# A change to a kernel

A Trainium2 kernel in Tile for eight cores. Each change is traced through the code before it is run; then its result is given, and at the end why.

## The inputs

From the reference program:

~~~python
D_MODEL = 1024
BATCH = 1
SEQ = 512
DEPTH = 2
N_A = DEPTH // 2
N_B = DEPTH - N_A
MIX_W = D_MODEL
MEM_W = D_MODEL
IN_W = MIX_W + MEM_W
POOL_WINDOWS = (2, 4, 8, 16)
N_POOL = len(POOL_WINDOWS)
POOL_C = MIX_W // N_POOL
DIFF_HEADS = 4
DIFF_HD = 128
DIFF_VD = 2 * DIFF_HD
Q_BLOCK = 128
SUBLN_EPS = 1e-5
ROPE_THETA = 500000.0
ROT_DIM = DIFF_HD // 4
N_MEM = 256
MEM_HEADS = 4
MEM_HD = MEM_W // MEM_HEADS
D_FF = ((8 * D_MODEL // 3 + 255) // 256) * 256
NORM_EPS = 1e-6
kernel_name = "yoco_pool_diffattn_memory_block"
_drawn_inputs = setup_float32
def setup_float32(seed: int = 0) -> dict:
    key = jax.random.key(0)
    ks = jax.random.split(key, 24)
    f32 = jnp.float32
    def nrm(k, shape, fan_in):
        return jax.random.normal(k, shape, f32) * (fan_in ** -0.5)
    def gain(k, shape):
        return 1.0 + 0.02 * jax.random.normal(k, shape, f32)
    return {
        "x": jax.random.normal(ks[0], (BATCH, SEQ, D_MODEL), f32),
        "mem": jax.random.normal(ks[1], (BATCH, N_MEM, D_MODEL), f32),
        "w_in": nrm(ks[2], (DEPTH, D_MODEL, IN_W), D_MODEL),
        "w_out": nrm(ks[3], (DEPTH, IN_W, D_MODEL), IN_W),
        "g_mix": gain(ks[4], (DEPTH, D_MODEL)),
        "g_ffn": gain(ks[5], (DEPTH, D_MODEL)),
        "w_gate": nrm(ks[6], (DEPTH, D_MODEL, D_FF), D_MODEL),
        "w_up": nrm(ks[7], (DEPTH, D_MODEL, D_FF), D_MODEL),
        "w_down": nrm(ks[8], (DEPTH, D_FF, D_MODEL), D_FF),
        "g_mem": gain(ks[9], (DEPTH, D_MODEL)),
        "w_mem_kv": nrm(ks[10], (DEPTH, D_MODEL, 2 * MEM_W), D_MODEL),
        "pool_w": nrm(ks[11], (N_A, N_POOL, POOL_C, POOL_C), POOL_C),
        "pool_scale": 1.0 + 0.1 * jax.random.normal(ks[12], (N_A, MIX_W), f32),
        "g_kv": gain(ks[13], (D_MODEL,)),
        "w_kv": nrm(ks[14], (D_MODEL, DIFF_HEADS * 2 * DIFF_HD + DIFF_HEADS * DIFF_VD), D_MODEL),
        "lam_q1": 0.1 * jax.random.normal(ks[15], (N_B, DIFF_HD), f32),
        "lam_k1": 0.1 * jax.random.normal(ks[16], (N_B, DIFF_HD), f32),
        "lam_q2": 0.1 * jax.random.normal(ks[17], (N_B, DIFF_HD), f32),
        "lam_k2": 0.1 * jax.random.normal(ks[18], (N_B, DIFF_HD), f32),
        "g_subln": gain(ks[19], (N_B, DIFF_VD)),
        "g_final": gain(ks[20], (D_MODEL,)),
    }
def setup_float32(seed=0):
    import zlib
    import numpy as np
    out = dict(_drawn_inputs(seed))
    spreads = {}
    factors = {'g_mix': 3.506,
     'g_ffn': 2.816,
     'g_mem': 8.0,
     'g_kv': 4.97,
     'g_subln': 8.0,
     'g_final': 2.945}
    for name, (base, spread) in spreads.items():
        noise = np.random.default_rng([zlib.crc32(name.encode()), seed]).standard_normal(out[name].shape)
        drawn = base * np.exp(spread * noise) if base else spread * noise
        out[name] = __import__('jax').numpy.asarray(drawn.astype(out[name].dtype))
    for name, factor in factors.items():
        out[name] = (out[name] * factor).astype(out[name].dtype)
    return out
def setup_inputs():
    return {k: jnp.asarray(v).astype(jnp.bfloat16) for k, v in setup_float32(0).items()}
~~~

## The kernel

This version passes the check below. Parts that the changes do not touch are left out, as marked.

~~~python
import math
import ml_dtypes
import numpy as np
import concourse.bass as bass
from concourse import mybir
BF = mybir.dt.bfloat16
F32 = mybir.dt.float32
HF = mybir.dt.float16
ACTF = mybir.ActivationFunctionType
OP = mybir.AluOpType
AX = mybir.AxisListType
GROUPS = [list(range(8))]
EIGHT = ("core_a", "core_b", "hbm")
FOUR = ("core_a", "core_b")
NEG = -1.0e30
LAM_INIT = 0.8 - 0.6 * math.exp(-0.3)
FT = ((0, 128), (128, 128), (256, 96))
def input_shard_spec():
    return {
        "w_gate": (None, None, EIGHT),
        "w_up": (None, None, EIGHT),
        "w_down": (None, EIGHT, None),
        "pool_w": (None, FOUR, None, None),
        "pool_scale": (None, FOUR),
    }
def _const_shared():
# ... lines 27 to 32 left out
    for r in range(8):
        for p in range(16):
            c[r * 16 + p, 128 + (r % 2) * 16 + p] = 1.0
            c[r * 16 + p, 160 + p] = 1.0
            for ch in range(4):
                for q in range(2):
                    c[r * 16 + p, 336 + (ch * 2 + q) * 128 + ch * 32 + q * 16 + p] = 1.0
    return c.astype(ml_dtypes.bfloat16)
def _const_quad():
    i = np.arange(128)
    return (((i[:, None] % 32) == (i[None, :] % 32)) / 1024.0).astype(np.float32)
def _const_core():
    out = np.zeros((8, 128, 768), np.float32)
    for pid in range(8):
        g, s = pid // 2, pid % 2
        w = 2 ** (g + 1)
        i = np.arange(128)[:, None]
        t = np.arange(128)[None, :]
        eye = (i == t).astype(np.float32)
        band = ((i <= t) & (i > t - w)).astype(np.float32)
        pd = band / w - eye
        pf = band / np.minimum(t + 1, w) - eye
        po = (i - 128 > t - w).astype(np.float32) / w
        out[pid, :, 0:128] = pf if s == 0 else pd
        out[pid, :, 128:256] = pd
        if s == 1:
            out[pid, 0:16, 256:384] = po[112:128]
        out[pid, 16:32, 384:512] = po[112:128]
        k = np.arange(256)[None, :]
        out[pid, :, 512:768] = np.where(k <= s * 128 + i, 0.0, NEG)
    return out.astype(ml_dtypes.bfloat16)
# ... lines 64 to 77 left out
def kernel(tc, ins, outs):
    nc = tc.nc
    out = outs[0]
    V, A, P, PE, SP = nc.vector, nc.scalar, nc.gpsimd, nc.tensor, nc.sync
# ... lines 82 to 84 left out
    d_shared = nc.inline_tensor(_const_shared(), name="c_shared")
    d_quad = nc.inline_tensor(_const_quad(), name="c_quad")
    d_core = nc.inline_tensor(_const_core(), name="c_core")
    d_rope = nc.inline_tensor(_const_rope(), name="c_rope")
    SYNC = mybir.DependencyInfo(mybir.DependencyClass.Sync, mybir.DependencyReason.DATA)
    ET = mybir.EngineType
    with tc.sbuf_pool(name="wts", bufs=1) as wp, tc.sbuf_pool(name="work", bufs=2) as kp, tc.psum_pool(
        name="ps", bufs=1
    ) as pp, tc.manual_schedule(engines={ET.PE, ET.Activation, ET.DVE, ET.Pool, ET.SP}):
# ... lines 94 to 96 left out
        def W(shape, dt, name):
            return cur["pool"].tile(shape, dt, name=name)
        def S1(shape, dt, name):
            return sp.tile(shape, dt, name=name)
        def mm(shape, name, dt=F32):
            return pp.tile(shape, dt, name=name, tag="mm", bufs=6)
        def hp(shape, name, dt=F32):
            return pp.tile(shape, dt, name=name, tag="hp", bufs=2)
        def gate(dma, after):
            if after is not None:
                tc.add_manual_dep(dma.ins, after.ins.name, SYNC, reason="pace bulk load")
        def kpd(ap):
            return ap.rearrange("(k p) d -> p k d", p=128)
        def bc(ap, n):
            return ap.unsqueeze(2).to_broadcast([ap.shape[0], ap.shape[1], n])
        def cols(t, src, j, after=None):
            gate(SP.dma_start(out=t[:, :, j * 256:(j + 1) * 256], in_=kpd(src[:, bass.ds(grp * 256 + j * 1024, 256)])), after)
        def rows(t, src, j, after=None):
            gate(SP.dma_start(out=t[:, 2 * j:2 * j + 2, :], in_=kpd(src[bass.ds(grp * 256 + j * 1024, 256), :])), after)
        x, mem = ins["x"], ins["mem"]
# ... lines 117 to 119 left out
        cs = W([128, 1360], BF, "cs")
        A.dma_start(out=cs[:, 0:336], in_=d_shared[:, 0:336])
# ... lines 122 to 127 left out
        vecs2 = W([28, 128], BF, "vecs2")
        for r0, nm in ((0, "g_mix"), (16, "g_mem")):
            SP.dma_start(out=vecs[r0:r0 + 16, :], in_=ins[nm][:, :].rearrange("l (k p) -> (l k) p", p=128))
        x_raw = S1([128, 2, 1024], BF, "x_raw")
# ... lines 132 to 134 left out
        w_in0 = S1([128, 8, 512], BF, "w_in0")
        cols(w_mkv0, ins["w_mem_kv"][0], 0)
        xh_raw = S1([32, 1024], BF, "xh_raw")
# ... lines 138 to 146 left out
        cc_t = W([128, 768], BF, "cc_t")
        SP.dma_start(out=cc_t[:], in_=d_core[bass.ds(pid, 1), :, :].rearrange("a p f -> (a p) f"))
        w_pool = S1([128, 2, 256], BF, "w_pool")
        SP.dma_start(out=w_pool[:], in_=kpd(ins["pool_w"][0, 0]))
        w_out0 = S1([128, 4, 1024], BF, "w_out0")
# ... lines 152 to 156 left out
        def ffn_tiles(l):
            return [W([128, 8, 352], BF, f"wg{l}"), W([128, 8, 352], BF, f"wu{l}"), W([128, 3, 1024], BF, f"wd{l}")]
        def load_col(w, i, src, after=None):
            gate(SP.dma_start(out=w[i][:], in_=kpd(src)), after)
        def load_d(w, l, after=None):
            gate(SP.dma_start(out=w[2][:, 0:2, :], in_=kpd(ins["w_down"][l, 0:256, :])), after)
            gate(SP.dma_start(out=w[2][0:96, 2, :], in_=ins["w_down"][l, 256:352, :]), after)
        w_mkv1 = W([128, 8, 512], BF, "w_mkv1")
# ... lines 165 to 168 left out
        ident = cs[:, 0:128]
# ... lines 170 to 176 left out
        quad = W([128, 128], F32, "quad")
        recv0 = [W([128, 1024], HF, f"recv0{h}") for h in range(2)]
# ... lines 179 to 182 left out
        fin_g = [W([128, 8, 256], BF, f"fin_g{h}") for h in range(2)]
        bufs = [t[:] for t in recv0 + recvf + recv1 + xgf + xg1 + fin_g]
        with tc.collective(replica_groups=GROUPS, shared_outs=bufs, sems=16) as cc:
            semq = list(cc.sems)
            def xchg(dst, src, **kw):
                sem = semq.pop(0)
                inc = cc.remote_dma_broadcast_einops(dst, src, remote_sem=sem, **kw)
                cc.wait_inc(sem, inc, acquire=[dst])
            def rstd_of(ss, n, eps, name):
                r = kp.tile([ss.shape[0], 1], F32, name=name)
                A.activation(r[:], ss, ACTF.Ln, bias=epst[eps][0:ss.shape[0], :], scale=1.0 / n)
                A.activation(r[:], r[:], ACTF.Exp, scale=-0.5)
                return r
            def row_ss(raw, rows, name, on_dve):
                sq = kp.tile([rows, 1024], BF, name="sqj" + ("v" if on_dve else "a"), bufs=1)
                ss = kp.tile([rows, 1], F32, name="ss_" + name, bufs=1)
                if on_dve:
                    V.scalar_tensor_tensor(sq[:], raw, 1.0, raw, OP.mult, OP.mult, accum_out=ss[:])
                else:
                    A.activation(sq[:], raw, ACTF.Square, accum_out=ss[:])
                return ss
            def row_scale(raw, r, rows):
                xn = kp.tile([rows, 1024], HF, name="xnj", tag="xnj", bufs=3)
                V.tensor_scalar(xn[:], raw, r[:], None, OP.mult)
                return xn
            def row_tr(xn, rows, name):
                tp = mm([128, 8, rows], name, HF)
                for k in range(8):
                    PE.transpose(tp[:, k, :], xn[:, k * 128:(k + 1) * 128], identh[0:rows, 0:rows])
                return tp
# ... lines 213 to 218 left out
            G_FFN = (gB[:, 0:8], gB[:, 8:16])
            G_KV = gB[:, 16:24]
            def evac(dst, tp, g, lo, hi, n):
                V.tensor_tensor(dst[:, lo:hi, :], tp[:, lo:hi, :], bc(g[:, lo:hi], n), op=OP.mult)
            def evac_act(dst, tp, g, lo, hi):
                for k in range(lo, hi):
                    A.activation(dst[:, k, :], tp[:, k, :], ACTF.Copy, scale=g[:, k:k + 1])
# ... lines 226 to 239 left out
            x0n = row_scale(x_raw[:, 0, :], rx0, 128)
            tx0 = row_tr(x0n, 128, "tx0")
            sx1 = row_ss(x_raw[:, 1, :], 128, "x1", False)
            rx1 = rstd_of(sx1[:], 1024.0, 1e-6, "rx1")
            evac(memT0[:, :, 128:256], tm1, G_MEM0, 0, 5, 128)
            evac_act(memT0[:, :, 128:256], tm1, G_MEM0, 5, 8)
            x1n = row_scale(x_raw[:, 1, :], rx1, 128)
            tx1 = row_tr(x1n, 128, "tx1")
            ssh = row_ss(xh_raw[:], 32, "xh", False)
            rh = rstd_of(ssh[:], 1024.0, 1e-6, "rh")
            evac(xT[:, :, 0:128], tx0, gA[:, 0:8], 0, 8, 128)
            evac(xT[:, :, 128:256], tx1, gA[:, 0:8], 0, 5, 128)
            evac_act(xT[:, :, 128:256], tx1, gA[:, 0:8], 5, 8)
            def mem_kv(mT, w, l):
                km = W([128, 2, 256], HF, f"km{l}")
                vm = W([128, 2, 256], HF, f"vm{l}")
                ps = mm([128, 2, 256], "kvps")
                for dt in range(2):
                    for k in range(8):
                        PE.matmul(ps[:, dt, :], lhsT=w[:, k, dt * 128:(dt + 1) * 128], rhs=mT[:, k, :], start=k == 0, stop=k == 7)
                A.copy(km[:], ps[:])
                yield km, vm
                ps = mm([128, 2, 256], "kvps")
                for mt in range(2):
                    for k in range(8):
                        PE.matmul(ps[:, mt, :], lhsT=mT[:, k, mt * 128:(mt + 1) * 128], rhs=w[:, k, 256:512], start=k == 0, stop=k == 7)
                A.copy(vm[:], ps[:])
                yield km, vm
            g = mem_kv(memT0, w_mkv0, 0)
            km0, vm0 = next(g)
            def softmax(sc, n, name):
                nmx = kp.tile([128, 1], F32, name="nmx_" + name)
                V.tensor_reduce(nmx[:], sc, AX.X, OP.max, negate=True)
                p = kp.tile([128, n], HF, name=f"p_{name}")
                l = kp.tile([128, 1], F32, name="l_" + name)
                A.activation(p[:], sc, ACTF.Exp, bias=nmx[:], accum_out=l[:])
                r = kp.tile([128, 1], F32, name="rl_" + name)
                V.reciprocal(r[:], l[:])
                return p, r
            def mem_attn(qT, km, vm, dst, name):
                sc = mm([128, 256], "msc")
                for dt in range(2):
                    PE.matmul(sc[:], lhsT=qT[:, dt, :], rhs=km[:, dt, :], start=dt == 0, stop=dt == 1)
                p, r = softmax(sc[:], 256, "m" + name)
                V.tensor_scalar(p[:], p[:], r[:], None, OP.mult)
                yield
                tp = mm([128, 2, 128], "mpt", HF)
                for mt in range(2):
                    PE.transpose(tp[:, mt, :], p[:, mt * 128:(mt + 1) * 128], identh[:])
                pT = kp.tile([128, 2, 128], HF, name="mpT")
                V.tensor_copy(pT[:], tp[:])
                yield
                o = mm([128, 2, 128], "mo")
                for dt in range(2):
                    for mt in range(2):
                        PE.matmul(o[:, dt, :], lhsT=vm[:, mt, dt * 128:(dt + 1) * 128], rhs=pT[:, mt, :], start=mt == 0, stop=mt == 1)
                A.copy(dst, o[:])
                yield
            def out_proj(mixT, w, dst):
                send = kp.tile([128, 1024], HF, name="send1")
                ps = [mm([128, 512], "ops") for _ in range(2)]
                def part(kts, first):
                    for n in range(2):
                        for i, kt in enumerate(kts):
                            mk["ops"] = PE.matmul(ps[n][:], lhsT=mixT[:, kt, :], rhs=w[:, kt, n * 512:(n + 1) * 512], start=first and i == 0, stop=not first and i == 1, skip_group_check=True)
                part((2, 3), True)
                yield
                part((0, 1), False)
                V.tensor_copy(send[:, 0:512], ps[0][:])
                A.copy(send[:, 512:1024], ps[1][:])
                xchg(dst[:], send[:], rearrange="R (S p) f -> S (R p) f")
                yield
            mk = {}
            mix0 = S1([128, 4, 256], HF, "mix0")
            u = S1([128, 2, 256], HF, "u")
            uh = S1([32, 256], HF, "uh")
            def q_tile(t):
                ps = mm([128, 2, 128], "qps")
                for dt in range(2):
                    for k in range(8):
                        PE.matmul(ps[:, dt, :], lhsT=w_in0[:, k, 256 + dt * 128:384 + dt * 128], rhs=xT[:, k, t * 128:(t + 1) * 128], start=k == 0, stop=k == 7)
                q = S1([128, 2, 128], HF, f"q0{t}")
                A.activation(q[:], ps[:], ACTF.Copy, scale=0.0625)
                return q
            def u_tile(t):
                ps = mm([128, 256], "ups")
                for k in range(8):
                    PE.matmul(ps[:], lhsT=xT[:, k, t * 128:(t + 1) * 128], rhs=w_in0[:, k, 0:256], start=k == 0, stop=k == 7)
                A.copy(u[:, t, :], ps[:])
            def pool_tile(t):
                pl = kp.tile([128, 2, 128], HF, name="pl")
                ps = mm([128, 2, 128], "plps")
                for ct in range(2):
                    c0 = ct * 128
                    PE.matmul(ps[:, ct, :], lhsT=u[:, t, c0:c0 + 128], rhs=cc_t[:, t * 128:(t + 1) * 128], start=True, stop=False)
                    PE.matmul(ps[:, ct, :], lhsT=uh[:, c0:c0 + 128], rhs=cc_t[0:32, 256 + t * 128:384 + t * 128], start=False, stop=True)
                V.tensor_copy(pl[:], ps[:])
                return pl
            def pool_out(t, pl):
                ps = mm([128, 2, 128], "yps")
                for et in range(2):
                    for ct in range(2):
                        PE.matmul(ps[:, et, :], lhsT=w_pool[:, ct, et * 128:(et + 1) * 128], rhs=pl[:, ct, :], start=ct == 0, stop=ct == 1)
                sl = slice(t * 128, (t + 1) * 128)
                A.activation(mix0[:, 0, sl], ps[:, 0, :], ACTF.Copy, scale=gB[:, 24:25])
                V.tensor_scalar(mix0[:, 1, sl], ps[:, 1, :], gB[:, 25:26], None, OP.mult)
            def mattn0(t, q):
                return mem_attn(q[:], km0, vm0, mix0[:, 2:4, t * 128:(t + 1) * 128], f"0{t}")
            q00 = q_tile(0)
            xhn = row_scale(xh_raw[:], rh, 32)
            txh = row_tr(xhn, 32, "txh")
            evac(memT1[:, :, 0:128], tm0, G_MEM1, 0, 8, 128)
            evac(xT[:, :, 256:288], txh, gA[:, 0:8], 0, 8, 32)
            next(g)
            evac(memT1[:, :, 128:256], tm1, G_MEM1, 0, 8, 128)
            ma0 = mattn0(0, q00)
            next(ma0)
            uhps = mm([32, 256], "uhps")
            for k in range(8):
                PE.matmul(uhps[:], lhsT=xT[:, k, 256:288], rhs=w_in0[:, k, 0:256], start=k == 0, stop=k == 7)
            A.copy(uh[:], uhps[:])
            vt2 = hp([128, 28], "vt2", BF)
            PE.transpose(vt2[:], vecs2[:], ident[0:28, 0:28])
            V.tensor_copy(gB[:], vt2[:])
            u_tile(0)
            next(ma0)
            q01 = q_tile(1)
            pl0 = pool_tile(0)
            next(ma0)
            pool_out(0, pl0)
            po0 = out_proj(mix0[:, :, 0:128], w_out0, recv0[0])
            next(po0)
            next(po0)
            ma1 = mattn0(1, q01)
            next(ma1)
            u_tile(1)
            g = mem_kv(memT1, w_mkv1, 1)
            next(g)
            next(ma1)
            pl1 = pool_tile(1)
            next(ma1)
            pool_out(1, pl1)
            po1 = out_proj(mix0[:, :, 128:256], w_out0, recv0[1])
            next(po1)
            def norm_part(hsrc, g, dst, keep=None):
                sq = kp.tile([128, 8, 32], BF, name="nsq")
                A.activation(sq[:], hsrc, ACTF.Square)
                hg = hsrc
                if g is not None:
                    hgt = kp.tile([128, 8, 32], F32, name="hg")
                    V.tensor_tensor(hgt[:], hsrc, bc(g, 32), op=OP.mult)
                    hg = hgt[:]
                if keep is not None:
                    V.tensor_copy(keep[:], hsrc)
                yield
                ss = hp([128, 32], "ss")
                for k in range(8):
                    PE.matmul(ss[:], lhsT=ones, rhs=sq[:, k, :], start=k == 0, stop=k == 7)
                r = kp.tile([128, 32], F32, name="nr")
                A.activation(r[:], ss[:], ACTF.Ln, bias=epst[1e-6][:])
                A.activation(r[:], r[:], ACTF.Exp, scale=-0.5)
                xn = kp.tile([128, 16, 8, 2], HF, name="nxn")
                V.tensor_tensor(
                    xn[:].rearrange("p t k q -> p k q t"),
                    hg.rearrange("p k (q t) -> p k q t", q=2),
                    r[:].rearrange("p (q t) -> p q t", q=2).unsqueeze(1).to_broadcast([128, 8, 2, 16]),
                    op=OP.mult,
                )
                xchg(dst[:], xn[:].rearrange("p t k q -> p (t k q)"), repeat="R p c -> S p R c")
                yield
            def toks(xg):
                return xg[:].rearrange("p r c -> p (r c)").rearrange("p (t k q) -> p k q t", k=8, q=2)
            h1 = [W([128, 8, 32], F32, f"h1{h}") for h in range(2)]
            def first_sum(h):
                ps = hp([128, 8, 32], "fs0")
                for k in range(8):
                    PE.matmul(ps[:, k, :], lhsT=xo[:, h, k * 128:(k + 1) * 128], rhs=ident[0:32, 0:32], start=k == 0, stop=False, skip_group_check=True)
                yield
                for k in range(8):
                    mk["fs", h] = PE.matmul(ps[:, k, :], lhsT=recv0[h][:, k * 128:(k + 1) * 128], rhs=sel4, start=False, stop=k == 7, skip_group_check=True)
                yield from norm_part(ps[:], G_FFN[0], xgf[h], keep=h1[h])
            def mix_sum(h, hold, hn):
                ps = hp([128, 8, 32], "msum")
                for k in range(8):
                    PE.matmul(ps[:, k, :], lhsT=recv1[h][:, k * 128:(k + 1) * 128], rhs=sel4, start=True, stop=True)
                V.tensor_tensor(hn[:], ps[:], hold[:], op=OP.add)
                yield from norm_part(hn[:], G_FFN[1], xgf[h])
            def ffn_sum(h, hold, hn):
                ps = hp([128, 8, 32], "fsum")
                for q in range(2):
                    for k in range(8):
                        PE.matmul(ps[:, k, q * 16:(q + 1) * 16], lhsT=recvf[h][:, q, k * 128:(k + 1) * 128], rhs=sel8, start=True, stop=True)
                V.tensor_tensor(hn[:], ps[:], hold[:], op=OP.add)
                yield from norm_part(hn[:], None, xg1[h])
            def ffn(h, w, split=False):
                wg, wu, wd = w
                act = kp.tile([128, 3, 256], BF, name="act")
                xv = toks(xgf[h])
                for i, (f0, fs) in enumerate(FT):
                    gu = mm([128, 2, 256], "gu")
                    for j, wj in enumerate((wg, wu)):
                        for k in range(8):
                            last = PE.matmul(gu[0:fs, j, :], lhsT=wj[:, k, f0:f0 + fs], rhs=xv[:, k], start=k == 0, stop=k == 7)
                    th = kp.tile([128, 256], F32, name="th")
                    A.activation(th[0:fs, :], gu[0:fs, 0, :], ACTF.Exp, scale=-1.0)
                    A.activation(th[0:fs, :], th[0:fs, :], ACTF.Ln, bias=1.0)
                    A.activation(th[0:fs, :], th[0:fs, :], ACTF.Exp, scale=-1.0)
                    tg = kp.tile([128, 256], F32, name="tg")
                    V.tensor_tensor(tg[0:fs, :], th[0:fs, :], gu[0:fs, 0, :], op=OP.mult)
                    V.tensor_tensor(act[0:fs, i, :], tg[0:fs, :], gu[0:fs, 1, :], op=OP.mult)
                    yield last
                send = kp.tile([128, 2, 1024], HF, name="sendf")
                dps = {}
                for q in range(2):
                    for n in range(2):
                        dps[q, n] = mm([128, 512], "dps")
                for i, (f0, fs) in enumerate(FT):
                    for q in range(2):
                        for n in range(2):
                            last = PE.matmul(dps[q, n][:], lhsT=act[0:fs, i, q * 128:(q + 1) * 128], rhs=wd[0:fs, i, n * 512:(n + 1) * 512], start=i == 0, stop=i == 2, skip_group_check=True)
                    if i == 1 and split:
                        yield last
                for q in range(2):
                    for n in range(2):
                        (V.tensor_copy if n == 0 else A.copy)(send[:, q, n * 512:(n + 1) * 512], dps[q, n][:])
                xchg(recvf[h][:], send[:], rearrange="R (S p) q f -> S (R p) q f")
                yield last
            f0, f1 = first_sum(0), first_sum(1)
            next(f0)
            next(f0)
            cols(w_mkv1, ins["w_mem_kv"][1], 1, mk["fs", 0])
            SP.dma_start(out=cs[:, 336:1360], in_=d_shared[:, 336:1360])
            SP.dma_start(out=quad[:], in_=d_quad[:, :])
            next(po1)
            next(f0)
            next(f1)
# ... lines 476 to 495 left out
            m0 = next(fa)
            load_d(ffn0, 0, m0)
            cols(w_kv, ins["w_kv"], 0, m0)
            cols(w_kv, ins["w_kv"], 1, m0)
            SP.dma_start(out=rope[:], in_=d_rope[bass.ds(pid, 1), :, :, :].rearrange("a p i t -> (a p) i t"))
            for j, nm in enumerate(("lam_q1", "lam_k1", "lam_q2", "lam_k2")):
                SP.dma_start(out=lamv[:, j, :], in_=ins[nm][0:1, :].to_broadcast([128, 128]))
            for c in range(4):
                SP.dma_start(out=gfin[c * 32:(c + 1) * 32, :], in_=ins["g_final"][c * 256:(c + 1) * 256].unsqueeze(0).to_broadcast([32, 256]))
            next(fa)
            next(fa)
            next(fb)
# ... lines 508 to 514 left out
            for k in range(4):
                V.tensor_scalar(w_kvh[:, k, :], w_kv[:, k, :], G_KV[:, k:k + 1], None, OP.mult)
            next(sa)
            next(fb)
            for k in range(4, 8):
                V.tensor_scalar(w_kvh[:, k, :], w_kv[:, k, :], G_KV[:, k:k + 1], None, OP.mult)
            next(sa)
            next(fb)
            m3 = next(fb)
            rows(w_out1, ins["w_out"][1], 1, m3)
            rows(w_out1, ins["w_out"][1], 0, m3)
            for k in range(8):
                V.tensor_scalar(w_inh[:, k, :], w_in1[:, k, :], G_MIX1[:, k:k + 1], None, OP.mult)
            prod = kp.tile([128, 2, 128], F32, name="prod", tag="hg")
# ... lines 529 to 538 left out
            def rope_apply(dst, n, col, name):
                rps = mm([32, 2, n], "rps")
                for c in range(2):
                    PE.matmul(rps[:, c, :], lhsT=perm, rhs=dst[:, c, :], start=True, stop=True)
                cosb = rope[:, 0, col:col + n].unsqueeze(1).to_broadcast([32, 2, n])
                sinb = rope[:, 1, col:col + n].unsqueeze(1).to_broadcast([32, 2, n])
                t1 = kp.tile([32, 2, n], HF, name="rt1" + name)
                t2 = kp.tile([32, 2, n], HF, name="rt2" + name)
                V.tensor_tensor(t1[:], dst[0:32], cosb, op=OP.mult)
                V.tensor_tensor(t2[:], rps[:], sinb, op=OP.mult)
                V.tensor_tensor(dst[0:32], t1[:], t2[:], op=OP.add)
            def mixer1(h):
# ... lines 551 to 554 left out
                mixT = kp.tile([128, 4, 128], HF, name="mixT")
                qd = kp.tile([128, 2, 128], HF, name="qd")
                qm = kp.tile([128, 2, 128], HF, name="qm")
                kps = mm([128, 2, 256], "kps")
                for c in range(2):
                    for k in range(8):
                        PE.matmul(kps[:, c, :], lhsT=w_kvh[:, k, c * 128:(c + 1) * 128], rhs=xv[:, k], start=k == 0, stop=k == 7)
                A.copy(kT[:, :, b:n], kps[:])
                yield "K"
                qps_ = mm([128, 4, 128], "qps1")
                def qmm(ms):
                    for m in ms:
                        for k in range(8):
                            mk["q", h] = PE.matmul(qps_[:, m, :], lhsT=w_inh[:, k, m * 128:(m + 1) * 128], rhs=xv[:, k, bass.ds(par, 1), :], start=k == 0, stop=k == 7)
# ... lines 569 to 577 left out
                def vmm(q):
                    for k in range(8):
                        PE.matmul(vps[:, q, :], lhsT=xv[:, k, q, :], rhs=w_kvh[:, k, 256:512], start=k == 0, stop=k == 7)
# ... lines 581 to 593 left out
                for c in range(2):
                    t = kp.tile([128, 1], F32, name=f"nmxd{c}")
                    V.tensor_reduce(t[:], scs[c], AX.X, OP.max, negate=True)
                    nm.append(t)
                for c in range(2):
                    pc = kp.tile([128, n], HF, name=f"pd{c}{h}", bufs=1)
                    lc = kp.tile([128, 1], F32, name=f"ld{c}")
# ... lines 601 to 603 left out
                r = [kp.tile([128, 1], F32, name=f"rd{c}") for c in range(2)]
                V.reciprocal(r[0][:], l[0][:])
                V.reciprocal(r[1][:], l[1][:])
                cf = kp.tile([128, 1], F32, name="cf")
# ... lines 608 to 615 left out
                aT = kp.tile([128, 4, 128], HF, name="aT")
# ... lines 617 to 622 left out
                osq = kp.tile([128, 256], BF, name="osq")
                oss = kp.tile([128, 1], F32, name="oss")
                A.activation(osq[:], o[:], ACTF.Square, scale=r[0][:], accum_out=oss[:])
                rs = rstd_of(oss[:], 256.0, 1e-5, "ors")
                on = kp.tile([128, 256], HF, name="on")
# ... lines 628 to 639 left out
                yield "ops"
            def run(gen, upto):
                while next(gen) != upto:
                    pass
            a, b = mixer1(0), mixer1(1)
            run(a, "K")
            next(sb)
            run(a, "Qm")
            next(sb)
            run(a, "sc")
            load_col(ffn1, 0, ins["w_gate"][1], mk["q", 0])
            load_col(ffn1, 1, ins["w_up"][1], mk["q", 0])
            load_d(ffn1, 1, mk["q", 0])
            run(b, "K")
            run(a, "dpt")
            run(b, "Qm")
            run(a, "pre")
            run(b, "Qd")
            run(a, "ops")
            run(b, "V1")
            run(b, "sc")
            sa = mix_sum(0, h2[0], h3[0])
            run(b, "mpt")
            next(sa)
            run(b, "dpt")
            next(sa)
            run(b, "pre")
            fa, fb = ffn(0, ffn1, split=True), ffn(1, ffn1, split=True)
            next(fa)
            run(b, "ops")
            next(fa)
            next(fa)
            sb = mix_sum(1, h2[1], h3[1])
            next(sb)
            next(fa)
            next(sb)
            next(fa)
            next(fb)
            next(fb)
            next(fb)
            next(fb)
            def final(h):
                hz = kp.tile([128, 8, 128], BF, name="hz")
                V.memset(hz[:], 0.0)
                for c in range(4):
                    V.tensor_copy(hz[:, 2 * c:2 * c + 2, c * 32:(c + 1) * 32], h3[h][:, 2 * c:2 * c + 2, :])
                fs = hp([128, 256], "fin")
                for k in range(8):
                    PE.matmul(fs[:, (k % 2) * 128:(k % 2) * 128 + 128], lhsT=hz[:, k, :], rhs=ident, start=k == 0, stop=False, skip_group_check=True)
                yield
                for q in range(2):
                    for c in range(4):
                        PE.matmul(fs[:], lhsT=selp[c * 2 + q], rhs=recvf[h][:, q, c * 256:(c + 1) * 256], start=False, stop=q == 1 and c == 3, skip_group_check=True)
                junk = kp.tile([128, 256], BF, name="osq")
                ss = kp.tile([128, 1], F32, name="fss")
                A.activation(junk[:], fs[:], ACTF.Square, accum_out=ss[:])
                sp_ = mm([128, 1], "fsp")
                PE.matmul(sp_[:], lhsT=quad[:], rhs=ss[:], start=True, stop=True)
                r = rstd_of(sp_[:], 1.0, 1e-6, "fr")
                fo = kp.tile([128, 256], BF, name="fo")
                V.scalar_tensor_tensor(fo[:], fs[:], r[:], gfin[:], OP.mult, OP.mult)
                xchg(fin_g[h][:], fo[:], repeat="R p c -> S p R c")
                ov = out[0, h * 256:(h + 1) * 256, :].rearrange("(q r p) (c f) -> c q p r f", q=2, p=16, c=4)
                for c in range(4):
                    for q in range(2):
                        i = c * 32 + q * 16
                        (SP if q == 0 else A).dma_start(out=ov[c, q], in_=fin_g[h][i:i + 16, :, :])
                yield
            e0, e1 = final(0), final(1)
            next(e0)
            next(e1)
            next(fb)
# ... lines 712 to 715 left out
~~~

## The check

Each version is built for the chip and then run in the instruction-level simulator with its race detector on. The run must end, and the outputs must be finite and agree with the reference within bounds. A version can fail by a data race, a semaphore race, a deadlock, NaN or inf, wrong values, a read of memory that it has not written, or a refusal by the build. The simulator fills memory that was never written with NaN and refuses most reads of bytes that still belong to an earlier tile. Tile gives a tile its slot at its first write; tiles of one tag take their slots in the order in which the code first writes them, while other ready work may be reordered; a deadlock over slots is found when the kernel is built.

## Change 1, to the kernel above

~~~diff
--- before.py
+++ after.py
@@ -36,11 +36,11 @@
             c[r * 16 + p, 160 + p] = 1.0
             for ch in range(4):
                 for q in range(2):
-                    c[r * 16 + p, 336 + (ch * 2 + q) * 128 + ch * 32 + q * 16 + p] = 1.0
+                    c[r * 16 + p, 336 + (ch * 2 + q) * 128 + (q * 16 + p) * 4 + ch] = 1.0
     return c.astype(ml_dtypes.bfloat16)
 def _const_quad():
     i = np.arange(128)
-    return (((i[:, None] % 32) == (i[None, :] % 32)) / 1024.0).astype(np.float32)
+    return (((i[:, None] // 4) == (i[None, :] // 4)) / 1024.0).astype(np.float32)
 def _const_core():
     out = np.zeros((8, 128, 768), np.float32)
     for pid in range(8):
@@ -239,17 +239,11 @@
             rx0 = rstd_of(sx0[:], 1024.0, 1e-6, "rx0")
             x0n = row_scale(x_raw[:, 0, :], rx0, 128)
             tx0 = row_tr(x0n, 128, "tx0")
-            sx1 = row_ss(x_raw[:, 1, :], 128, "x1", False)
-            rx1 = rstd_of(sx1[:], 1024.0, 1e-6, "rx1")
             evac(memT0[:, :, 128:256], tm1, G_MEM0, 0, 5, 128)
             evac_act(memT0[:, :, 128:256], tm1, G_MEM0, 5, 8)
-            x1n = row_scale(x_raw[:, 1, :], rx1, 128)
-            tx1 = row_tr(x1n, 128, "tx1")
+            evac(xT[:, :, 0:128], tx0, gA[:, 0:8], 0, 8, 128)
             ssh = row_ss(xh_raw[:], 32, "xh", False)
             rh = rstd_of(ssh[:], 1024.0, 1e-6, "rh")
-            evac(xT[:, :, 0:128], tx0, gA[:, 0:8], 0, 8, 128)
-            evac(xT[:, :, 128:256], tx1, gA[:, 0:8], 0, 5, 128)
-            evac_act(xT[:, :, 128:256], tx1, gA[:, 0:8], 5, 8)
             def mem_kv(mT, w, l):
                 km = W([128, 2, 256], HF, f"km{l}")
                 vm = W([128, 2, 256], HF, f"vm{l}")
@@ -295,92 +289,7 @@
                         PE.matmul(o[:, dt, :], lhsT=vm[:, mt, dt * 128:(dt + 1) * 128], rhs=pT[:, mt, :], start=mt == 0, stop=mt == 1)
                 A.copy(dst, o[:])
                 yield
-            def out_proj(mixT, w, dst):
-                send = kp.tile([128, 1024], HF, name="send1")
-                ps = [mm([128, 512], "ops") for _ in range(2)]
-                def part(kts, first):
-                    for n in range(2):
-                        for i, kt in enumerate(kts):
-                            mk["ops"] = PE.matmul(ps[n][:], lhsT=mixT[:, kt, :], rhs=w[:, kt, n * 512:(n + 1) * 512], start=first and i == 0, stop=not first and i == 1, skip_group_check=True)
-                part((2, 3), True)
-                yield
-                part((0, 1), False)
-                V.tensor_copy(send[:, 0:512], ps[0][:])
-                A.copy(send[:, 512:1024], ps[1][:])
-                xchg(dst[:], send[:], rearrange="R (S p) f -> S (R p) f")
-                yield
             mk = {}
-            mix0 = S1([128, 4, 256], HF, "mix0")
-            u = S1([128, 2, 256], HF, "u")
-            uh = S1([32, 256], HF, "uh")
-            def q_tile(t):
-                ps = mm([128, 2, 128], "qps")
-                for dt in range(2):
-                    for k in range(8):
-                        PE.matmul(ps[:, dt, :], lhsT=w_in0[:, k, 256 + dt * 128:384 + dt * 128], rhs=xT[:, k, t * 128:(t + 1) * 128], start=k == 0, stop=k == 7)
-                q = S1([128, 2, 128], HF, f"q0{t}")
-                A.activation(q[:], ps[:], ACTF.Copy, scale=0.0625)
-                return q
-            def u_tile(t):
-                ps = mm([128, 256], "ups")
-                for k in range(8):
-                    PE.matmul(ps[:], lhsT=xT[:, k, t * 128:(t + 1) * 128], rhs=w_in0[:, k, 0:256], start=k == 0, stop=k == 7)
-                A.copy(u[:, t, :], ps[:])
-            def pool_tile(t):
-                pl = kp.tile([128, 2, 128], HF, name="pl")
-                ps = mm([128, 2, 128], "plps")
-                for ct in range(2):
-                    c0 = ct * 128
-                    PE.matmul(ps[:, ct, :], lhsT=u[:, t, c0:c0 + 128], rhs=cc_t[:, t * 128:(t + 1) * 128], start=True, stop=False)
-                    PE.matmul(ps[:, ct, :], lhsT=uh[:, c0:c0 + 128], rhs=cc_t[0:32, 256 + t * 128:384 + t * 128], start=False, stop=True)
-                V.tensor_copy(pl[:], ps[:])
-                return pl
-            def pool_out(t, pl):
-                ps = mm([128, 2, 128], "yps")
-                for et in range(2):
-                    for ct in range(2):
-                        PE.matmul(ps[:, et, :], lhsT=w_pool[:, ct, et * 128:(et + 1) * 128], rhs=pl[:, ct, :], start=ct == 0, stop=ct == 1)
-                sl = slice(t * 128, (t + 1) * 128)
-                A.activation(mix0[:, 0, sl], ps[:, 0, :], ACTF.Copy, scale=gB[:, 24:25])
-                V.tensor_scalar(mix0[:, 1, sl], ps[:, 1, :], gB[:, 25:26], None, OP.mult)
-            def mattn0(t, q):
-                return mem_attn(q[:], km0, vm0, mix0[:, 2:4, t * 128:(t + 1) * 128], f"0{t}")
-            q00 = q_tile(0)
-            xhn = row_scale(xh_raw[:], rh, 32)
-            txh = row_tr(xhn, 32, "txh")
-            evac(memT1[:, :, 0:128], tm0, G_MEM1, 0, 8, 128)
-            evac(xT[:, :, 256:288], txh, gA[:, 0:8], 0, 8, 32)
-            next(g)
-            evac(memT1[:, :, 128:256], tm1, G_MEM1, 0, 8, 128)
-            ma0 = mattn0(0, q00)
-            next(ma0)
-            uhps = mm([32, 256], "uhps")
-            for k in range(8):
-                PE.matmul(uhps[:], lhsT=xT[:, k, 256:288], rhs=w_in0[:, k, 0:256], start=k == 0, stop=k == 7)
-            A.copy(uh[:], uhps[:])
-            vt2 = hp([128, 28], "vt2", BF)
-            PE.transpose(vt2[:], vecs2[:], ident[0:28, 0:28])
-            V.tensor_copy(gB[:], vt2[:])
-            u_tile(0)
-            next(ma0)
-            q01 = q_tile(1)
-            pl0 = pool_tile(0)
-            next(ma0)
-            pool_out(0, pl0)
-            po0 = out_proj(mix0[:, :, 0:128], w_out0, recv0[0])
-            next(po0)
-            next(po0)
-            ma1 = mattn0(1, q01)
-            next(ma1)
-            u_tile(1)
-            g = mem_kv(memT1, w_mkv1, 1)
-            next(g)
-            next(ma1)
-            pl1 = pool_tile(1)
-            next(ma1)
-            pool_out(1, pl1)
-            po1 = out_proj(mix0[:, :, 128:256], w_out0, recv0[1])
-            next(po1)
             def norm_part(hsrc, g, dst, keep=None):
                 sq = kp.tile([128, 8, 32], BF, name="nsq")
                 A.activation(sq[:], hsrc, ACTF.Square)
@@ -457,21 +366,109 @@
                     for q in range(2):
                         for n in range(2):
                             last = PE.matmul(dps[q, n][:], lhsT=act[0:fs, i, q * 128:(q + 1) * 128], rhs=wd[0:fs, i, n * 512:(n + 1) * 512], start=i == 0, stop=i == 2, skip_group_check=True)
-                    if i == 1 and split:
+                    if i < 2 and split:
                         yield last
                 for q in range(2):
                     for n in range(2):
                         (V.tensor_copy if n == 0 else A.copy)(send[:, q, n * 512:(n + 1) * 512], dps[q, n][:])
                 xchg(recvf[h][:], send[:], rearrange="R (S p) q f -> S (R p) q f")
                 yield last
+            def out_proj(mixT, w, dst):
+                send = kp.tile([128, 1024], HF, name="send1")
+                ps = [mm([128, 512], "ops") for _ in range(2)]
+                def part(kts, first):
+                    for n in range(2):
+                        for i, kt in enumerate(kts):
+                            mk["ops"] = PE.matmul(ps[n][:], lhsT=mixT[:, kt, :], rhs=w[:, kt, n * 512:(n + 1) * 512], start=first and i == 0, stop=not first and i == 1, skip_group_check=True)
+                part((2, 3), True)
+                yield
+                part((0, 1), False)
+                V.tensor_copy(send[:, 0:512], ps[0][:])
+                A.copy(send[:, 512:1024], ps[1][:])
+                xchg(dst[:], send[:], rearrange="R (S p) f -> S (R p) f")
+                yield
+            mix0 = S1([128, 4, 256], HF, "mix0")
+            u = S1([128, 2, 256], HF, "u")
+            uh = S1([32, 256], HF, "uh")
+            def q_tile(t):
+                ps = mm([128, 2, 128], "qps")
+                for dt in range(2):
+                    for k in range(8):
+                        PE.matmul(ps[:, dt, :], lhsT=w_in0[:, k, 256 + dt * 128:384 + dt * 128], rhs=xT[:, k, t * 128:(t + 1) * 128], start=k == 0, stop=k == 7)
+                q = S1([128, 2, 128], HF, f"q0{t}")
+                A.activation(q[:], ps[:], ACTF.Copy, scale=0.0625)
+                return q
+            def u_tile(t):
+                ps = mm([128, 256], "ups")
+                for k in range(8):
+                    PE.matmul(ps[:], lhsT=xT[:, k, t * 128:(t + 1) * 128], rhs=w_in0[:, k, 0:256], start=k == 0, stop=k == 7)
+                A.copy(u[:, t, :], ps[:])
+            def pool_tile(t):
+                pl = kp.tile([128, 2, 128], HF, name="pl")
+                ps = mm([128, 2, 128], "plps")
+                for ct in range(2):
+                    c0 = ct * 128
+                    PE.matmul(ps[:, ct, :], lhsT=u[:, t, c0:c0 + 128], rhs=cc_t[:, t * 128:(t + 1) * 128], start=True, stop=False)
+                    PE.matmul(ps[:, ct, :], lhsT=uh[:, c0:c0 + 128], rhs=cc_t[0:32, 256 + t * 128:384 + t * 128], start=False, stop=True)
+                V.tensor_copy(pl[:], ps[:])
+                return pl
+            def pool_out(t, pl):
+                ps = mm([128, 2, 128], "yps")
+                for et in range(2):
+                    for ct in range(2):
+                        PE.matmul(ps[:, et, :], lhsT=w_pool[:, ct, et * 128:(et + 1) * 128], rhs=pl[:, ct, :], start=ct == 0, stop=ct == 1)
+                sl = slice(t * 128, (t + 1) * 128)
+                A.activation(mix0[:, 0, sl], ps[:, 0, :], ACTF.Copy, scale=gB[:, 24:25])
+                V.tensor_scalar(mix0[:, 1, sl], ps[:, 1, :], gB[:, 25:26], None, OP.mult)
+            def mattn0(t, q):
+                return mem_attn(q[:], km0, vm0, mix0[:, 2:4, t * 128:(t + 1) * 128], f"0{t}")
+            q00 = q_tile(0)
+            evac(memT1[:, :, 0:128], tm0, G_MEM1, 0, 8, 128)
+            xhn = row_scale(xh_raw[:], rh, 32)
+            sx1 = row_ss(x_raw[:, 1, :], 128, "x1", False)
+            rx1 = rstd_of(sx1[:], 1024.0, 1e-6, "rx1")
+            txh = row_tr(xhn, 32, "txh")
+            evac(xT[:, :, 256:288], txh, gA[:, 0:8], 0, 8, 32)
+            evac(memT1[:, :, 128:256], tm1, G_MEM1, 0, 8, 128)
+            x1n = row_scale(x_raw[:, 1, :], rx1, 128)
+            u_tile(0)
+            ma0 = mattn0(0, q00)
+            next(ma0)
+            uhps = mm([32, 256], "uhps")
+            for k in range(8):
+                PE.matmul(uhps[:], lhsT=xT[:, k, 256:288], rhs=w_in0[:, k, 0:256], start=k == 0, stop=k == 7)
+            A.copy(uh[:], uhps[:])
+            vt2 = hp([128, 28], "vt2", BF)
+            PE.transpose(vt2[:], vecs2[:], ident[0:28, 0:28])
+            V.tensor_copy(gB[:], vt2[:])
+            next(g)
+            next(ma0)
+            pl0 = pool_tile(0)
+            next(ma0)
+            tx1 = row_tr(x1n, 128, "tx1")
+            pool_out(0, pl0)
+            po0 = out_proj(mix0[:, :, 0:128], w_out0, recv0[0])
+            next(po0)
+            next(po0)
+            evac(xT[:, :, 128:256], tx1, gA[:, 0:8], 0, 5, 128)
+            evac_act(xT[:, :, 128:256], tx1, gA[:, 0:8], 5, 8)
+            q01 = q_tile(1)
+            u_tile(1)
             f0, f1 = first_sum(0), first_sum(1)
             next(f0)
+            ma1 = mattn0(1, q01)
+            next(ma1)
+            g = mem_kv(memT1, w_mkv1, 1)
+            next(g)
             next(f0)
-            cols(w_mkv1, ins["w_mem_kv"][1], 1, mk["fs", 0])
-            SP.dma_start(out=cs[:, 336:1360], in_=d_shared[:, 336:1360])
-            SP.dma_start(out=quad[:], in_=d_quad[:, :])
+            next(ma1)
+            pl1 = pool_tile(1)
+            next(ma1)
+            next(f0)
+            pool_out(1, pl1)
+            po1 = out_proj(mix0[:, :, 128:256], w_out0, recv0[1])
             next(po1)
-            next(f0)
+            next(po1)
             next(f1)
             next(f1)
             next(f1)
@@ -495,13 +492,15 @@
             fa, fb = ffn(0, ffn0), ffn(1, ffn0, split=True)
             m0 = next(fa)
             load_d(ffn0, 0, m0)
+            cols(w_mkv1, ins["w_mem_kv"][1], 1, m0)
             cols(w_kv, ins["w_kv"], 0, m0)
             cols(w_kv, ins["w_kv"], 1, m0)
+            SP.dma_start(out=cs[:, 336:1360], in_=d_shared[:, 336:1360])
+            SP.dma_start(out=quad[:], in_=d_quad[:, :])
             SP.dma_start(out=rope[:], in_=d_rope[bass.ds(pid, 1), :, :, :].rearrange("a p i t -> (a p) i t"))
             for j, nm in enumerate(("lam_q1", "lam_k1", "lam_q2", "lam_k2")):
                 SP.dma_start(out=lamv[:, j, :], in_=ins[nm][0:1, :].to_broadcast([128, 128]))
-            for c in range(4):
-                SP.dma_start(out=gfin[c * 32:(c + 1) * 32, :], in_=ins["g_final"][c * 256:(c + 1) * 256].unsqueeze(0).to_broadcast([32, 256]))
+            SP.dma_start(out=gfin[:].rearrange("(t c) f -> t c f", c=4), in_=ins["g_final"][:].rearrange("(c f) -> c f", c=4).unsqueeze(0).to_broadcast([32, 4, 256]))
             next(fa)
             next(fa)
             next(fb)
@@ -514,15 +513,14 @@
             sa = ffn_sum(0, h1[0], h2[0])
             for k in range(4):
                 V.tensor_scalar(w_kvh[:, k, :], w_kv[:, k, :], G_KV[:, k:k + 1], None, OP.mult)
+            next(fb)
             next(sa)
             next(fb)
+            next(sa)
             for k in range(4, 8):
                 V.tensor_scalar(w_kvh[:, k, :], w_kv[:, k, :], G_KV[:, k:k + 1], None, OP.mult)
-            next(sa)
             next(fb)
-            m3 = next(fb)
-            rows(w_out1, ins["w_out"][1], 1, m3)
-            rows(w_out1, ins["w_out"][1], 0, m3)
+            next(fb)
             for k in range(8):
                 V.tensor_scalar(w_inh[:, k, :], w_in1[:, k, :], G_MIX1[:, k:k + 1], None, OP.mult)
             prod = kp.tile([128, 2, 128], F32, name="prod", tag="hg")
@@ -558,7 +556,7 @@
                 kps = mm([128, 2, 256], "kps")
                 for c in range(2):
                     for k in range(8):
-                        PE.matmul(kps[:, c, :], lhsT=w_kvh[:, k, c * 128:(c + 1) * 128], rhs=xv[:, k], start=k == 0, stop=k == 7)
+                        mk["k", h] = PE.matmul(kps[:, c, :], lhsT=w_kvh[:, k, c * 128:(c + 1) * 128], rhs=xv[:, k], start=k == 0, stop=k == 7)
                 A.copy(kT[:, :, b:n], kps[:])
                 yield "K"
                 qps_ = mm([128, 4, 128], "qps1")
@@ -641,48 +639,11 @@
             def run(gen, upto):
                 while next(gen) != upto:
                     pass
-            a, b = mixer1(0), mixer1(1)
-            run(a, "K")
-            next(sb)
-            run(a, "Qm")
-            next(sb)
-            run(a, "sc")
-            load_col(ffn1, 0, ins["w_gate"][1], mk["q", 0])
-            load_col(ffn1, 1, ins["w_up"][1], mk["q", 0])
-            load_d(ffn1, 1, mk["q", 0])
-            run(b, "K")
-            run(a, "dpt")
-            run(b, "Qm")
-            run(a, "pre")
-            run(b, "Qd")
-            run(a, "ops")
-            run(b, "V1")
-            run(b, "sc")
-            sa = mix_sum(0, h2[0], h3[0])
-            run(b, "mpt")
-            next(sa)
-            run(b, "dpt")
-            next(sa)
-            run(b, "pre")
-            fa, fb = ffn(0, ffn1, split=True), ffn(1, ffn1, split=True)
-            next(fa)
-            run(b, "ops")
-            next(fa)
-            next(fa)
-            sb = mix_sum(1, h2[1], h3[1])
-            next(sb)
-            next(fa)
-            next(sb)
-            next(fa)
-            next(fb)
-            next(fb)
-            next(fb)
-            next(fb)
             def final(h):
                 hz = kp.tile([128, 8, 128], BF, name="hz")
                 V.memset(hz[:], 0.0)
                 for c in range(4):
-                    V.tensor_copy(hz[:, 2 * c:2 * c + 2, c * 32:(c + 1) * 32], h3[h][:, 2 * c:2 * c + 2, :])
+                    V.tensor_copy(hz[:, 2 * c:2 * c + 2, c::4], h3[h][:, 2 * c:2 * c + 2, :])
                 fs = hp([128, 256], "fin")
                 for k in range(8):
                     PE.matmul(fs[:, (k % 2) * 128:(k % 2) * 128 + 128], lhsT=hz[:, k, :], rhs=ident, start=k == 0, stop=False, skip_group_check=True)
@@ -699,16 +660,49 @@
                 fo = kp.tile([128, 256], BF, name="fo")
                 V.scalar_tensor_tensor(fo[:], fs[:], r[:], gfin[:], OP.mult, OP.mult)
                 xchg(fin_g[h][:], fo[:], repeat="R p c -> S p R c")
-                ov = out[0, h * 256:(h + 1) * 256, :].rearrange("(q r p) (c f) -> c q p r f", q=2, p=16, c=4)
-                for c in range(4):
-                    for q in range(2):
-                        i = c * 32 + q * 16
-                        (SP if q == 0 else A).dma_start(out=ov[c, q], in_=fin_g[h][i:i + 16, :, :])
-                yield
+                ov = out[0, h * 256:(h + 1) * 256, :].rearrange("(q r p) (c f) -> q (p c) r f", q=2, p=16, c=4)
+                for q in range(2):
+                    (SP if q == 0 or h == 0 else A).dma_start(out=ov[q], in_=fin_g[h][q * 64:(q + 1) * 64, :, :])
+                yield
+            a, b = mixer1(0), mixer1(1)
+            run(a, "K")
+            next(sb)
+            run(a, "Qm")
+            next(sb)
+            run(a, "sc")
+            run(b, "K")
+            rows(w_out1, ins["w_out"][1], 1, mk["k", 1])
+            rows(w_out1, ins["w_out"][1], 0, mk["k", 1])
+            load_col(ffn1, 0, ins["w_gate"][1], mk["k", 1])
+            load_col(ffn1, 1, ins["w_up"][1], mk["k", 1])
+            load_d(ffn1, 1, mk["k", 1])
+            run(a, "dops")
+            run(b, "Qm")
+            run(a, "dot")
+            run(b, "Qd")
+            run(a, "ops")
+            run(b, "sc")
+            sa = mix_sum(0, h2[0], h3[0])
+            run(b, "mpt")
+            next(sa)
+            run(b, "dpt")
+            next(sa)
+            run(b, "ops")
+            fa, fb = ffn(0, ffn1, split=True), ffn(1, ffn1, split=True)
+            next(fa)
+            next(fa)
+            sb = mix_sum(1, h2[1], h3[1])
+            next(sb)
+            next(fa)
+            next(sb)
+            next(fa)
+            next(fa)
+            next(fa)
             e0, e1 = final(0), final(1)
             next(e0)
             next(e1)
-            next(fb)
+            for _ in range(6):
+                next(fb)
             next(e0)
             next(e1)
             late_cm.__exit__(None, None, None)
~~~

### Trace

1. The hunks, in order.
 - `_const_shared`: `selp` columns in `cs[:,336:1360]` go from `ch*32 + q*16 + p` to `(q*16+p)*4 + ch`.
 - `_const_quad`: groups go from `%32` to `//4`.
 - Prologue: x1's norm, transpose and evacuation move later; tags `mm`, `xnj`, `sqja`.
 - `out_proj` through the `po1` calls move below `ffn`; order changes over `mm`, `hp` and semaphores.
 - `ffn`: `if i < 2 and split` adds one yield.
 - Second half of `w_mkv1`, `cs` tail and `quad` loads move behind `m0`.
 - `gfin`: four DMAs become one.
 - `fb`/`sa` calls are reordered; `w_out1` loads move to `mk["k", 1]`.
 - Mixer and FFN tail reordered; new names "dops", "dot".
 - `final`: `c::4`, and two output DMAs per half instead of eight.

2. Layout of `final`. New row = 4t+c, with t = q*16+p. `hz[:, 2*c:2*c+2, c::4]` for c=0 takes columns 0,4,…,124; for c=3 it takes 3,7,…,127. Each is 32 columns, matching `h3[h][:, 2c:2c+2, :]` of [128,2,32], so the V copy is legal SBUF to SBUF. The identity matmul for k=5 (c=2, odd) puts features 640..767 in PSUM columns 128..255 of rows 4t+2. `selp[c*2+q]` sends recv row r*16+p to (q*16+p)*4+c: first q=0,c=0,p=0 gives row 0; q=1,c=3,p=15 gives 31*4+3 = 127. Both halves agree.

3. Accumulation in `fs`. Only k=0 has `start`, on columns 0..127. The PSUM page of the Trainium skill says that this clears the bits of the whole bank on the written quadrants, so k=1 overwrites columns 128..255 and the rest add. The tile is 1 KiB wide, one bank. `quad` with `//4` sums rows 4t..4t+3, the four feature quarters of one token, divided by 1024. The RMS is right.

4. Output view. `"(q r p) (c f) -> q (p c) r f"`: p steps 1024 and c steps 256 with count 4, so (p c) merges into 64 steps of 256. Source `fin_g[h][q*64:(q+1)*64, :, :]` holds row q*64+4p+c and the pair (r,f). For q=1,p=2,c=3,r=5 the source row is 75 and the token is 128+80+2, columns 768..1023. This is the intended element, and each output is named once.

5. `gfin`. Is the single DMA sound? The destination is `gfin[:].rearrange("(t c) f -> t c f", c=4)`, with steps [4 rows,32],[1 row,4],[1,256]; the source steps are [0,32],[256,4],[1,256]. The DMA page of the Trainium skill warns that an SBUF-side pattern whose non-leading dim steps whole partitions mis-addresses on the chip. As written, c is such a dim. Unlike the page's example `(k p) f -> p k f`, however, t and c are in storage order: 32 steps of 4 rows with 4 steps of one row is the plain walk over 128 rows. Read flat, row 4t+c receives `g_final[c*256:...]`, exactly the values step 2 needs, and all 128 rows are written. Were c taken inside a partition, rows not divisible by 4 would stay unwritten and `V.scalar_tensor_tensor(fo...)` would read them. The printed lines do not show which form reaches the queue. This remains the largest open risk.

6. Generator counts. A split `ffn` now yields 3+2+1 = 6. Layer 1: `fa` is advanced 2+1+1+1+1 = 6, `fb` six times in the loop. Layer 0 `fb` has 1+4 printed calls against 1+3 earlier, one more for one more yield, the hidden call count being unchanged. `first_sum` has three yields; `f0` is advanced three times and `po1` twice. `m3` is no longer used in printed lines.

7. Prologue slots, `mm` with six. Tiles tm0, tm1, tx0, kvps, qps, txh fill six; `ups` of `u_tile(0)` needs a release. Does it close a cycle? tm0's last reader, `evac(memT1[:, :, 0:128], ...)`, stands before it on V and depends only on its own inputs; tx0 is also evacuated before. No reader of an old tile waits on `ups`. `x1n` waits for `rx1` on ACT, behind `q00`'s copy, which needs `xT[:, :, 0:128]`, evacuated earlier on V. It closes. `xnj` has three slots: x1n may stay live until `tx1`, since no printed row_scale follows.

8. Late tx1. `tx1` is written before yps and two ops tiles, four live in all, and evacuated before `q_tile(1)` and `u_tile(1)` read `xT[:, :, 128:256]`. `vm0` is copied by `next(g)` before the third step of `ma0`; `gB` is written before `pool_out` reads columns 24 and 25. `uh` precedes both pool tiles.

9. `f0` moved between the pieces of tile 1. Its PE matmuls wait on `recv0[0]`, whose send was issued by `po0` earlier on every core, so no core waits on something behind its own wait. `fs0` and `ss` take the two `hp` slots in turn; vt2 is drained earlier. Exchange order becomes po0, f0, po1, identical on all cores; totals stay 2 each for recv0, xgf, recvf, xg1, recv1, xgf, recvf, fin_g: 16 of 16 semaphores.

10. Reused receive buffers. A layer-1 `xgf[0]` send follows receipt of `recv1[0]` from peers, whose sends follow all layer-0 `ffn` work on PE in code order. Second writes to `recvf` follow that in turn. The order of `fb` against `e0`, `e1` leaves `hp` with two `fin` tiles; `fb` uses only `mm` (gu three, dps four, six slots, with gu drained by ACT and V before). No cycle.

11. Moved loads. `selp` and `quad` are read only in printed `final`, long after `m0`. `w_mkv1` columns 256..511 are read by the second `next(g)`, which lies in left-out lines; its place relative to `m0` cannot be checked. `w_out1` is loaded before `run(a, "dops")`; `mk["k", 1]` is set by `run(b, "K")` just above. `out_proj`'s reads for the mixer, and the yields "dops" and "dot", lie in left-out parts of `mixer1`.

12. `dps` across new yields. With `fb` paused after i=0, four `mm` tiles are held; between come only `sa` pieces on `hp` and V, and no further `mm` writer in the printed lines. The pending groups live in separate banks, so no `start` clears another.

13. Weighing. The permutation is consistent in all five places, and counts, slots and semaphores close. The riskiest new access is the `gfin` DMA, closed only under the in-order reading of `"(t c) f -> t c f"`; failing that, an unwritten read in `final` would be met first. Second is the hidden reader of `w_mkv1`. The forecast is that the version passes, with real doubt left on `gfin`.

Verdict before the run: it passes the check (chance of passing: 62 in 100).

### Result

The version read memory that it had not written, or went out of bounds.

~~~text
concourse.bass_interp.WorkerFailure: Worker process crashed during simulation: 1 (exit code 1), 2 (exit code 1), 3 (exit code 1), 4 (exit code 1), 5 (exit code 1), 6 (exit code 1), 7 (exit code 1), 8 (exit code 1)
Worker 1 raised ValueError: gfin_614: access pattern [[1024, 32], [1, 1024]] at element offset 0, with 2-byte elements, spans bytes [0, 2048) of each partition, counted from the tensor's first byte there, but the tensor's bytes there are [0, 512). On trn2 a run past the end does not wrap into the next partition: it lands on whatever is allocated after the tensor in the same one. Keep the access inside the tensor, or allocate one tensor that covers the whole range
(The other workers' errors are in this exception's `raised`, and on stderr.)
~~~

## Trying a fix

Step 5 of the trace found this fault. In the message `gfin_614` has pattern [[1024, 32], [1, 1024]]: t steps partitions, while c and f merge into 2048 bytes against a 512-byte row. One repair takes c outside each pattern: four DMAs, each writing rows `c::4`.

~~~diff
--- before.py
+++ after.py
@@ -501,5 +501,6 @@
             for j, nm in enumerate(("lam_q1", "lam_k1", "lam_q2", "lam_k2")):
                 SP.dma_start(out=lamv[:, j, :], in_=ins[nm][0:1, :].to_broadcast([128, 128]))
-            SP.dma_start(out=gfin[:].rearrange("(t c) f -> t c f", c=4), in_=ins["g_final"][:].rearrange("(c f) -> c f", c=4).unsqueeze(0).to_broadcast([32, 4, 256]))
+            for c in range(4):
+                SP.dma_start(out=gfin[c::4, :], in_=ins["g_final"][c * 256:(c + 1) * 256].unsqueeze(0).to_broadcast([32, 256]))
             next(fa)
             next(fa)
~~~

Each destination becomes [[1024, 32], [1, 256]]: dim 0 alone picks partitions c, c+4, up to c+124, and the run is 512 bytes, inside the row. The four cover all 128 rows with the values the new order needs. The new risk is a partition step of four in a DMA, though the message accepted 1024 in dim 0. A fault in the later mixer or `final` may have been hidden, so some doubt remains. Chance of passing: 82 in 100.

The patched version passed the check.

The run confirms that the four loads into `gfin[c::4, :]` stay inside the tensor and that the permuted rows agree with the reference; the patched version was not run on a chip. The patch cures the fault and keeps the new row order. It gives up only the folding of four loads into one. No run tested the change's other hunks alone.

## Why change 1 failed

The deciding rule is on the Trainium skill's SBUF and DMA pages: an operand's partition comes from dim 0 alone, and every later dim runs on inside that partition. Before the change, each load named a block of 32 consecutive rows, `gfin[c * 32:(c + 1) * 32, :]`, so only dim 0 stepped partitions.

On a chip, the DMA page states that such a pattern builds, runs and lands in unrelated SBUF bytes: 1536 bytes past the tensor would be overwritten on 32 partitions, and the other 96 rows of `gfin` would stay unloaded.

The trace in hindsight. Step 5 reached the right line and cited the right rule, then set against it that "t and c are in storage order" and called the pattern "the plain walk over 128 rows". Storage order is a property of the flat reading, which the skill's SBUF page says the chip does not use. The step even wrote the steps as `[4 rows,32],[1 row,4],[1,256]`; the second entry is a whole-row step in a later dim, which settles the matter.

It then said that the printed lines do not show which form reaches the queue. They show enough: the three-dim view is the operand itself, and whether or not its last two dims are merged, they walk 1024 elements against a row of 256. So "all 128 rows are written" in step 5 is false, as is "The permutation is consistent in all five places" in step 13, since the load of `gfin` is one of the five. Step 5 thus raised the fault but did not settle it, and step 13 ranked as an open doubt what was certain on every schedule.

Steps 5 and 13 expected an unwritten read in `final` if the doubt came true; the run stopped earlier, at the DMA's own access.

In the patched version the doubt in steps 11 and 13 about the moved load of `w_mkv1` did not come true.

To carry over. When several row-block DMAs are folded into one through a split such as `(t c) f -> t c f` on an SBUF tile, check that only dim 0 steps partitions, and compare the elements of all later dims with the tile's row length. Four DMAs are one repair, not the only one: the blocking may also be done on the DRAM side, so long as the SBUF side steps partitions in dim 0 alone.
